# A change to a kernel

A Trainium2 kernel in raw Bass for eight cores. Each change is traced through the code before it is run; then its result is given, and at the end why.

## The inputs

From the reference program:

~~~python
D_MODEL = 1024
BATCH = 8
SEQ = 2048
DEPTH = 2
DEC_BATCH = 128
DEC_SEQ = 1
CHUNK = 128
D_A = D_MODEL
GMLP_HEADS = 4
GMLP_HEAD_DIM = D_A // GMLP_HEADS
D_B = D_MODEL
SSM_GROUP = 16
SSM_GROUPS = D_B // SSM_GROUP
SSM_STATE = 64
D_FF = 4 * D_MODEL
N_IN = 2 * D_A + D_B + 2 * D_MODEL
EPS = 1e-6
def setup_inputs(seed: int = 0) -> dict:
    key = jax.random.key(seed)
    ks = jax.random.split(key, 32)
    f32 = jnp.float32
    nrm = lambda k, shape, s: jax.random.normal(k, shape, f32) * s
    lam_im = jnp.tile(math.pi * jnp.arange(SSM_STATE, dtype=f32)[None, None, :], (DEPTH, SSM_GROUPS, 1))
    return {
        "x_prompt": nrm(ks[0], (BATCH, SEQ, D_MODEL), 1.0),
        "x_sample": nrm(ks[1], (DEC_BATCH, DEC_SEQ, D_MODEL), 1.0),
        "c_prompt": nrm(ks[2], (BATCH, D_MODEL), 1.0),
        "c_sample": nrm(ks[3], (DEC_BATCH, D_MODEL), 1.0),
        "state_ssm_re": nrm(ks[4], (DEPTH, DEC_BATCH, SSM_GROUPS, SSM_STATE), 0.5),
        "state_ssm_im": nrm(ks[5], (DEPTH, DEC_BATCH, SSM_GROUPS, SSM_STATE), 0.5),
        "w_ada": nrm(ks[6], (DEPTH, D_MODEL, 6 * D_MODEL), 0.5 * D_MODEL ** -0.5),
        "b_ada": nrm(ks[7], (DEPTH, 6 * D_MODEL), 0.01),
        "g_norm1": 1.0 + nrm(ks[8], (DEPTH, D_MODEL), 0.05),
        "g_norm2": 1.0 + nrm(ks[9], (DEPTH, D_MODEL), 0.05),
        "w_in": nrm(ks[10], (DEPTH, D_MODEL, N_IN), D_MODEL ** -0.5),
        "g_v": 1.0 + nrm(ks[11], (DEPTH, D_A), 0.05),
        "w_spatial": nrm(ks[12], (DEPTH, GMLP_HEADS, CHUNK, CHUNK), CHUNK ** -0.5),
        "b_spatial": 1.0 + nrm(ks[13], (DEPTH, GMLP_HEADS, CHUNK), 0.1),
        "lam_re": -0.5 * jnp.exp(nrm(ks[14], (DEPTH, SSM_GROUPS, SSM_STATE), 0.05)),
        "lam_im": lam_im,
        "log_dt": jax.random.uniform(ks[15], (DEPTH, SSM_GROUPS), f32, math.log(1e-3), math.log(1e-1)),
        "b_re": nrm(ks[16], (DEPTH, SSM_GROUPS, SSM_STATE, SSM_GROUP), (2 * SSM_GROUP) ** -0.5),
        "b_im": nrm(ks[17], (DEPTH, SSM_GROUPS, SSM_STATE, SSM_GROUP), (2 * SSM_GROUP) ** -0.5),
        "c_re": nrm(ks[18], (DEPTH, SSM_GROUPS, SSM_GROUP, SSM_STATE), (2 * SSM_STATE) ** -0.5),
        "c_im": nrm(ks[19], (DEPTH, SSM_GROUPS, SSM_GROUP, SSM_STATE), (2 * SSM_STATE) ** -0.5),
        "d_skip": nrm(ks[20], (DEPTH, D_B), 1.0),
        "w_glu": nrm(ks[21], (DEPTH, D_B, D_B), D_B ** -0.5),
        "b_glu": nrm(ks[22], (DEPTH, D_B), 0.01),
        "w_out": nrm(ks[23], (DEPTH, D_MODEL, D_MODEL), D_MODEL ** -0.5),
        "w_ff1": nrm(ks[24], (DEPTH, D_MODEL, D_FF), D_MODEL ** -0.5),
        "w_ff2": nrm(ks[25], (DEPTH, D_FF, D_MODEL), D_FF ** -0.5),
        "g_final": 1.0 + nrm(ks[26], (D_MODEL,), 0.05),
    }
~~~

## The kernel

This version passes the check below. Parts that the changes do not touch are left out, as marked.

~~~python
import numpy as np
import contextlib
import concourse.bass as bass
import concourse.mybir as mybir
from concourse.bass_utils import run_bass_kernel_spmd
F32 = mybir.dt.float32
BF16 = mybir.dt.bfloat16
I32 = mybir.dt.int32
AF = mybir.ActivationFunctionType
ALU = mybir.AluOpType
D = 1024
NT = 2064
# ... lines 13 to 16 left out
DEPTH = 2
# ... lines 18 to 20 left out
class Sig:
    def __init__(self, sem, seen):
        self.sem = sem
        self.n = 0
        self.seen = seen
        self.now = {}
    def one(self, key=None):
        self.n += 1
        self.now[key] = self.n
        return 1
    def dma(self, key=None):
        self.n += 16
        self.now[key] = self.n
        return 16
    def at(self, key):
        return self.seen[key] if self.seen else 1
class Eng:
# ... lines 38 to 40 left out
    def wait_ge(self, sig, value):
        if value > self.met.get(sig, 0):
            self.h.wait_ge(sig.sem, value)
            self.met[sig] = value
class Banks:
# ... lines 46 to 50 left out
    def take(self, e, sig, key):
# ... lines 52 to 56 left out
        self.user[b] = (sig, key)
        self.holding[key] = self.tiles[b]
        return self.tiles[b]
def advance(steps, n):
    for _ in range(n):
        next(steps, None)
# ... lines 63 to 88 left out
def build_once(seen):
# ... lines 90 to 127 left out
    tc_d = dscratch("tctab", [DEPTH, 8, 128, 2560], BF16)
# ... lines 129 to 148 left out
    bias_b = sb("bias_b", [128, 4, 128], BF16)
    msk = sb("msk", [128, 6], F32)
    s5c = sb("s5c", [128, 8, 32], F32)
    vss = sb("vss", [128, 2, 17], F32)
    vrs = sb("vrs", [128, 17], F32)
    WI = sb("WI", [16, 4, 16], BF16)
    chn = sb("chn", [128, 64], F32)
    smp = sb("smp", [128, 8, 16], F32)
    pst = [st.enter_context(nc.psum_tensor("ps%d" % i, [128, 512], F32)) for i in range(8)]
    nrm = [aux[:, 416 * i:416 * i + 416] for i in range(2)]
    tmp = [aux[:, 832 + 416 * i:1248 + 416 * i] for i in range(3)]
    aux_b = aux[:, 0:2048].bitcast(BF16)
    wsR = aux_b.rearrange("p (c h t) -> p c h t", c=16, h=2)
    KTx = aux_b.rearrange("p (s t m) -> p s t m", s=4, t=8)
    c_sb = aux[:, 0:136].rearrange("p (k n) -> p k n", n=17)
    vtm = x32[:, 0:8192].bitcast(BF16)
    sgb = x32[:, 0:8256].bitcast(BF16)
    Hst = x32[:, 8256:16448].bitcast(BF16).rearrange("p (g r a i w) -> p g r a i w", g=32, r=2, a=4, i=32)
    h0f = x32[:, 4096:5120]
    hT13 = x32[:, 5120:6144]
    hT24 = x32[:, 6144:7168]
    Ssm = x32[:, 7168:8192]
    GW = bB[:, 0:16384].rearrange("p (k t r m) -> p k t r m", k=8, t=8, r=2)
    vs32 = bB[0:16, 14448:16496].bitcast(F32)
    gv16 = bB[0:16, 12384:14432].bitcast(F32)
    h0b = hb[:, 0:1024].rearrange("p (g r t) -> p g r t", g=32, r=2)
    vs_bf = arena[0:16, 1536:2048].bitcast(BF16)
    E = [arena[:, 256 * i:256 * i + 256] for i in range(8)]
    Ec = [arena[:, 0:1024].rearrange("p (k i n) -> p i k n", k=4, i=4)[:, i, :, :] for i in range(4)]
    Ec += [t.rearrange("p (k n) -> p k n", k=4) for t in E[4:]]
    late_x = [x32[:, 13312 + 512 * i:13824 + 512 * i].rearrange("p (k n) -> p k n", k=8) for i in range(6)]
    late_h = [hb[:].bitcast(F32).rearrange("p (k n) -> p k n", k=8)[:, :, 624 + 64 * i:688 + 64 * i] for i in range(2)]
    late_a = [bA[:].bitcast(F32).rearrange("p (k n) -> p k n", k=8)[:, :, c:c + 64] for c in (832, 896, 960, 624, 688)]
    late_a.append(wsm[:].rearrange("p h t -> p (h t)").rearrange("p (k n) -> p k n", k=8))
    in_tb = [tb[:, 2 * i:2 * i + 2, :].rearrange("p a n -> p (a n)").bitcast(F32).rearrange("p (k n) -> p k n", k=8) for i in range(2)]
    B0 = [t.rearrange("p k (q h) -> p k q h", q=4) for t in late_x[0:2]]
    E0 = [t.rearrange("p k (q h) -> p k q h", q=4) for t in late_a[0:2] + in_tb + late_a[2:6]]
    slot_x = [x32[:, 13312 + 1024 * i:14336 + 1024 * i].bitcast(BF16).rearrange("p (k n) -> p k n", k=8) for i in range(2)]
    slot_arena = [arena[:, 1024 * i:1024 * i + 1024].bitcast(BF16).rearrange("p (k n) -> p k n", k=8) for i in range(2)]
    Ec0 = [arena[:].rearrange("p (k i n) -> p i k n", k=8, i=4)[:, i, :, :] for i in range(4)] + late_x[4:6] + late_h
    sigs = {}
    def sig(name):
        sigs[name] = Sig(st.enter_context(nc.semaphore(name)), seen.setdefault(name, {}))
        return sigs[name]
    mm_done = sig("mm_done")
    act_done = sig("act_done")
    dve_done = sig("dve_done")
    pool_done = sig("pool_done")
    const_ld = sig("const_ld")
    cs_ld = sig("cs_ld")
    car_ld = sig("car_ld")
    cast_ld = sig("cast_ld")
    x_ld = [sig("x_ld%d" % i) for i in range(5)]
    w_ld = [sig("w_ld%d" % i) for i in range(NWS)]
    lam_ld = sig("lam_ld")
    ac_st = sig("ac_st")
# ... lines 205 to 210 stand in the diff
    ws_ld = sig("ws_ld")
    gv_ld = sig("gv_ld")
    gv_st = sig("gv_st")
    ss_st = sig("ss_st")
    sp_st = sig("sp_st")
    xs_st = [sig("xs_st%d" % i) for i in range(5)]
    y_st = sig("y_st")
    banks = Banks(pst)
    pst_of = banks.holding
    kt_bank = {}
    block = st.enter_context(nc.Block())
    def xt(ti):
        t0, tn = TT[ti]
        return x32[:, 8 * t0:8 * t0 + 8 * tn].rearrange("p (k n) -> p k n", k=8)
    def bufk(b, k, t0, tn):
        return b[:, k * NT + t0:k * NT + t0 + tn]
    def place(k, lo, n):
        return bA[:, k * NT:k * NT + 2048].rearrange("p (b i c) -> p i b c", b=16, i=8)[:, lo:lo + n, :, :]
    def states_of(k, q):
        return Hst[:, 4 * k + q, :, :, :, :].rearrange("p r a i w -> p (r a) w i")
    def hcols(ti):
        return 384 if ti == 4 else 416
    AR, AI, CR, CI, A8R, A8I, ABR, ABI = (s5c[:, i, :] for i in range(8))
    LAST = {"S": 4, "V": 16, "U": 4, "GA": 4, "GB": 4, "GLU": 4, "OUT": 0, "fu0": 0}
    def u_units(half):
        blocks = range(4 * half, 4 * half + 4)
        return [(m, ti) for ti in (0, 1, 2) for m in blocks] + [(m, ti) for m in blocks for ti in (3, 4)]
    def half_units(name):
        return [(m, ti) for half in range(2) for ti in UP for m in range(4 * half, 4 * half + 4)]
    def wsrc(key):
        name, l, b = key
        c = slice(512 * b, 512 * b + 512)
        if name == "ada":
            return w_ada[l, :, c]
        if name in ("U", "V", "S", "GA", "GB"):
            base = {"U": 0, "V": 1024, "S": 2048, "GA": 3072, "GB": 4096}[name]
            return w_in[l, :, base + 512 * b:base + 512 * b + 512]
        if name == "GLU":
            return w_glu[l, :, c]
        if name == "OUT":
            return w_out[l, :, c]
        g = int(name[2])
        if name[:2] == "fu":
            return w_ff1[l, :, 1024 * g + 512 * b:1024 * g + 512 * b + 512]
        return w_ff2[l, 1024 * g:1024 * g + 1024, c]
    def freed(key):
        name, l, b = key
        if name == "ada":
            return ("mod", l, b)
        if name == "tc":
            return ("y", l, b, 4)
        if name == "V":
            return ("V", l, b, 16)
        return (name, l, 4 * b + 3, LAST.get(name, 4))
    @block.tensor
    def _(h):
# ... lines 267 to 521 left out
            g = int(name[2])
            for ti in UP:
                t0, tn = TT[ti]
                e.wait_ge(dve_done, dve_done.at(("fu%d" % g, l, 7, 0 if g == 0 else ti)))
                for m in range(4 * half, 4 * half + 4):
                    bank = banks.take(e, dve_done, (name, l, m, ti))
                    project(bank, s, m % 4, bA if g % 2 == 0 else bB, t0, tn, (name, l, m, ti))
        def ada_due():
            while SEQ[used[0]][0] == "ada":
                ada(*SEQ[used[0]][1:])
        first_norm_and_s()
        for l in range(DEPTH):
            states(l)
            for half in range(2):
                v_half(l, half)
                ada_due()
            for half in range(2):
                u_half(l, half)
                ada_due()
            for half in range(2):
                gate_half(l, "GA", half)
                ada_due()
            gate_half(l, "GB", 0)
            ada_due()
            s0 = kernel_of(l, 0)
            gate_half(l, "GB", 1)
            s5_out(l, s0)
            glu_half(l, 0)
            glu_half(l, 1)
            out_norm_and_fu0(l)
            for name in FFN[1:7]:
                for half in range(2):
                    (up_half if name[:2] == "fu" else down_half)(l, name, half)
                    ada_due()
            fd3_norm_and_s(l)
    def expand(h, out, in_, col):
        return h.activation(out=out, in_=in_, func=AF.Identity, scale=msk[:, col:col + 1])
    def coef_act(e, h, l):
        def sml(i):
            return arena[:, 96 * i:96 * i + 96]
        e.wait_ge(lam_ld, lam_ld.at(l))
        h.activation(out=sml(2), in_=sml(2), func=AF.Exp).then_inc(act_done.sem, act_done.one(("dt", l)))
        yield
        e.wait_ge(dve_done, dve_done.at(("lr", l)))
        h.activation(out=sml(5), in_=sml(3), func=AF.Exp).then_inc(act_done.sem, act_done.one(("er", l)))
        yield
        yield
        e.wait_ge(dve_done, dve_done.at(("ang", l)))
        h.activation(out=arena[:, 96 * 8:96 * 10], in_=arena[:, 96 * 8:96 * 10], func=AF.Sin, scale=6.28318).then_inc(
            act_done.sem, act_done.one(("sin", l)))
        yield
        yield
        e.wait_ge(dve_done, dve_done.at(("coef", l)))
        for i in range(4):
            h.dma_start(out=ac_d[l, :, i, :], in_=sml(12 + i)[0:64, 32:96]).then_inc(ac_st.sem, ac_st.dma(l))
        yield
# ... lines 578 to 588 stand in the diff
            if tau < 0:
                e.wait_ge(dve_done, dve_done.at(("bb", 0, 1)))
                G = (E0[5], E0[6])
            else:
                e.wait_ge(dve_done, dve_done.at(("wc", 0, 1, tau)))
                G = (E0[2], E0[3]) if tau % 2 == 0 else (E0[0], E0[1])
            for g2 in range(2):
# ... lines 596 to 607 stand in the diff
            e.wait_ge(dve_done, dve_done.at(("gw", 0, 1, tau)))
            G = (Ec0[6], Ec0[7]) if tau % 2 == 0 else (Ec0[2], Ec0[3])
            for g2 in range(2):
                for ri in range(2):
                    expand(h, GW[:, :, tau, ri, 64 * g2:64 * g2 + 64], G[ri], 4 + g2).then_inc(act_done.sem, act_done.one(("gw", 0, 1, tau)))
            yield
    def gen_act(e, h, l):
        n_out = [0]
        def stage_slot():
            i = n_out[0] % 2
            n_out[0] += 1
            if n_out[0] > 2:
                e.wait_ge(tab_st[i], tab_st[i].n)
            return i, aux_b[:, 1024 * i:1024 * i + 1024]
        e.wait_ge(dve_done, dve_done.at(("chn", l - 1)))
        e.wait_ge(act_done, act_done.at(("state", l - 1, 31)))
        h.dma_start(out=arena[:, 0:288], in_=lam_d[l]).then_inc(lam_ld.sem, lam_ld.dma(l))
        yield
        yield from coef_act(e, h, l)
        yield
        yield
        for part, hf in (("s", 0), ("c", 0), ("c", 1), ("s", 1)):
            cols = slice(256 * hf, 256 * hf + 256)
            if part == "s":
                if hf == 0:
                    e.wait_ge(ac_st, ac_st.at(l))
                    e.wait_ge(dve_done, dve_done.at(("powers", l)))
                else:
                    e.wait_ge(dve_done, dve_done.at(("gw", l, 1, 7)))
                    e.wait_ge(act_done, act_done.at(("gw", l, 1, 7)))
                for i, src in enumerate((Bre_d, Bim_d, Cre_d, Cim_d)):
                    h.dma_start(out=E[i], in_=src[l, :, cols]).then_inc(sin_ld.sem, sin_ld.dma((l, hf)))
                yield
                if hf:
                    yield
                for tau in range(-1, 9):
                    i, slot = stage_slot()
                    v = slot.rearrange("p (g r m) -> p g r m", g=16, r=2)
                    if tau < 0:
                        e.wait_ge(dve_done, dve_done.at(("bb", l, hf)))
                        G = (E[5], E[6])
                    else:
                        e.wait_ge(sin_ld, sin_ld.at((l, hf)))
                        e.wait_ge(dve_done, dve_done.at(("wc", l, hf, tau)))
                        G = (E[2], E[3]) if tau % 2 == 0 else (E[0], E[1])
                    for g2 in range(2):
                        for ri in range(2):
                            ins = expand(h, v[:, :, ri, 16 * g2:16 * g2 + 16], G[ri].rearrange("p (g h) -> p g h", g=16),
                                         g2 + (2 if ri == 1 and tau >= 0 else 0))
                            ins.then_inc(act_done.sem, act_done.one(("wc", l, hf, tau)))
                    e.wait_ge(act_done, act_done.at(("wc", l, hf, tau)))
                    base = 2304 if tau < 0 else 256 * tau
                    h.dma_start(out=tc_d[l, 4 * hf:4 * hf + 4, :, base:base + 256].rearrange("k p n -> p k n"),
                                in_=slot.rearrange("p (k n) -> p k n", k=4)).then_inc(tab_st[i].sem, tab_st[i].dma(("tc", l)))
                    yield
            else:
                if hf == 0:
                    e.wait_ge(dve_done, dve_done.at(("wc", l, 0, 8)))
                    e.wait_ge(act_done, act_done.at(("wc", l, 0, 8)))
# ... lines 667 to 669 left out
                for g in range(8):
                    src = ac_d[l:l + 1, 8 * g + 4 * hf:8 * g + 4 * hf + 4, :, :].rearrange("o k i n -> o (k i n)")
                    h.dma_start(out=arena[16 * g:16 * g + 16, 0:1024], in_=src.to_broadcast([16, 1024])).then_inc(cin_ld.sem, cin_ld.dma((l, hf)))
                for i, src in enumerate((Brc_d, Bic_d)):
                    h.dma_start(out=E[4 + i], in_=src[l, :, cols]).then_inc(cin_ld.sem, cin_ld.dma((l, hf)))
                yield
                yield
                for tau in range(8):
                    e.wait_ge(dve_done, dve_done.at(("gw", l, hf, tau)))
                    G = (Ec[6], Ec[7]) if tau % 2 == 0 else (Ec[2], Ec[3])
                    i, slot = stage_slot()
                    v = slot.rearrange("p (k r m) -> p k r m", k=4, r=2)
# ... lines 682 to 685 left out
                    h.dma_start(out=gw_d[4 * hf:4 * hf + 4, :, 256 * tau:256 * tau + 256].rearrange("k p n -> p k n"),
                                in_=slot.rearrange("p (k n) -> p k n", k=4)).then_inc(tab_st[i].sem, tab_st[i].dma("gw"))
                    yield
    def gen_dve(e, h, l, parts):
# ... lines 690 to 715 left out
        def coefficients():
# ... lines 717 to 780 left out
            dve_done.now["powers", l] = dve_done.n
        for part, hf in parts:
# ... lines 783 to 785 left out
            elif part == "s":
# ... lines 787 to 799 left out
                dve_done.now["wc", l, hf, 0] = dve_done.n
                yield
                yield
                for tau in range(1, 9):
                    (sr, si), (o_r, o_i) = ((v[2], v[3]), (v[0], v[1])) if tau % 2 else ((v[0], v[1]), (v[2], v[3]))
                    e.wait_ge(act_done, act_done.at(("wc", l, hf, tau - 2)))
                    last()
                    cmul(o_r, o_i, sr, si, f[0], f[1], v[4], v[7], ("wc", l, hf, tau))
# ... lines 808 to 835 left out
    def _(h):
# ... lines 837 to 866 left out
        def norm_root(N, order, j):
# ... lines 868 to 872 left out
            if j == 0 and N[0] == "n1" and N[1]:
                for i in range(2):
                    e.wait_ge(tab_st[i], tab_st[i].at(("tc", 1)))
# ... lines 876 to 892 left out
        def up_evac(name, l, m, ti):
            t0, tn = TT[ti]
            e.wait_ge(mm_done, mm_done.at((name, l, m, ti)))
            slot = tb_slot((name, l, m, ti))
            done(h.activation(out=slot[:, 0:tn], in_=pst_of[name, l, m, ti][:, 0:tn], func=AF.Relu), (name, l, m, ti))
# ... lines 898 to 915 left out
        def v_stage(l):
            if l == 0:
                own(("wc", 0, 1, 8))
                e.wait_ge(dve_done, dve_done.at(("wc", 0, 1, 8)))
            before = None
            for cb in range(2):
                for i in range(17):
# ... lines 923 to 930 left out
                    else:
                        e.wait_ge(dve_done, dve_done.at(("wc", l, 1, 8)))
                        for j in range(2):
                            e.wait_ge(tab_st[j], tab_st[j].at(("tc", l)))
                        done(h.activation(out=vs32[:, c], in_=p[0:16, :], func=AF.Gelu_apprx_tanh), ("vg", l, cb, i))
                        done(h.activation(out=vs_bf[:, c], in_=p[0:16, :], func=AF.Gelu_apprx_tanh), ("vgb", l, cb))
                    act_done.now["V", l, cb, i] = act_done.n
# ... lines 938 to 952 left out
        def u_stage(l):
            for half in range(2):
                scaled_matrices(l, half, 0)
                for m, ti in u_units(half):
# ... lines 957 to 960 left out
                    slot = tb_slot(("U", l, m, ti))
                    done(h.activation(out=slot[:, 0:tn], in_=pst_of["U", l, m, ti][:, 0:tn], func=AF.Gelu_apprx_tanh), ("U", l, m, ti))
        def state_copy(l, i):
            now = arena[:, 0:512] if i % 2 == 0 else arena[:, 1536:2048]
            e.wait_ge(dve_done, dve_done.at(("taken", l, i) if i < 31 else ("state", l, 31)))
            done(h.activation(out=Hst[:, :, :, :, i, :].rearrange("p g r a w -> p (g r a) w"), in_=now.rearrange("p (n w) -> p n w", w=2), func=AF.Copy),
                 ("state", l, i))
        def ga_stage(l):
            for n, (m, ti) in enumerate(half_units("GA")):
                if n >= 9 and n % 3 == 0:
                    state_copy(l, n // 3 - 3)
                t0, tn = TT[ti]
                e.wait_ge(mm_done, mm_done.at(("GA", l, m, ti)))
                slot = tb_slot(("GA", l, m, ti))
                done(h.activation(out=slot[:, 0:tn], in_=pst_of["GA", l, m, ti][:, 0:tn], func=AF.Sigmoid), ("GA", l, m, ti))
        def gb_half(l, half):
            for n, (m, ti) in enumerate(half_units("GB")[20 * half:20 * half + 20]):
                if n % 2:
                    state_copy(l, 11 + 10 * half + n // 2)
                t0, tn = TT[ti]
                e.wait_ge(mm_done, mm_done.at(("GB", l, m, ti)))
                done(h.activation(out=bufk(sgb, m, t0, tn), in_=pst_of["GB", l, m, ti][:, 0:tn], func=AF.Sigmoid), ("GB", l, m, ti))
        def kernel_evac(l, k):
            e.wait_ge(mm_done, mm_done.at(("kt", l, k)))
            e.wait_ge(pool_done, pool_done.at(("zero", l)))
            for q in range(4):
                p = slice(32 * q, 32 * q + 32)
                done(h.activation(out=KTx[p, k % 4, 1:8, 32 * q:32 * q + 32], in_=kt_bank[l, k][p, 32:256].rearrange("p (t m) -> p t m", t=7),
                                  func=AF.Copy), ("kt", l, k))
        def s5_out(l):
            for k in range(8):
                for b in (3, 2, 1, 0):
                    e.wait_ge(mm_done, mm_done.at(("y", l, k, b)))
                    done(h.activation(out=place(k, 2 * b, 2), in_=pst_of["z", l, k, b][:].rearrange("p (i b c) -> p i b c", i=2, b=16),
                                      func=AF.Gelu_apprx_tanh), ("z", l, k, b))
                    if b == 3 and 0 < k < 7:
                        kernel_evac(l, k + 1)
                e.wait_ge(mm_done, mm_done.at(("y", l, k, 4)))
                done(h.activation(out=bA[:, k * NT + 2048:k * NT + 2064], in_=pst_of["zs", l, k][:, 256:272], func=AF.Gelu_apprx_tanh),
                     ("zs", l, k))
        def glu_stage(l):
            for m, ti in half_units("GLU"):
                t0, tn = TT[ti]
                e.wait_ge(mm_done, mm_done.at(("GLU", l, m, ti)))
                slot = tb_slot(("GLU", l, m, ti))
                done(h.activation(out=slot[:, 0:tn], in_=pst_of["GLU", l, m, ti][:, 0:tn], func=AF.Sigmoid,
                                  bias=vec_sb[:, l, 72 + m:73 + m]), ("GLU", l, m, ti))
        def between(N, order, after):
            norm_a(N, order, 0)
            for j in range(4):
                norm_squares(N, order, j + 1)
                norm_b(N, order, j)
                if j < 3:
                    norm_root(N, order, j + 1)
            after(order[0])
            norm_root(N, order, 4)
            norm_b(N, order, 4)
            for ti in order[1:]:
                after(ti)
        h.dma_start(out=arena[:, 0:288], in_=lam_d[0]).then_inc(lam_ld.sem, lam_ld.dma(0))
        for to, src in ((late_x[0], Bre_d), (late_x[1], Bim_d), (in_tb[0], Cre_d), (in_tb[1], Cim_d)):
            h.dma_start(out=to.rearrange("p k n -> p (k n)"), in_=src[0]).then_inc(sin_ld.sem, sin_ld.dma((0, 1)))
        for i, src in enumerate((Brc_d, Bic_d)):
            h.dma_start(out=late_x[4 + i].rearrange("p k n -> p (k n)"), in_=src[0]).then_inc(cin_ld.sem, cin_ld.dma((0, 1)))
        e.wait_ge(cs_ld, cs_ld.at("cs"))
        done(h.activation(out=cs_bf[:], in_=c_sb, func=AF.Silu), "cs")
        advance(coef_act(e, h, 0), 20)
        N = ("n1", 0)
# ... lines 1029 to 1035 stand in the diff
        norm_squares(N, UP, 1)
        advance(for_features, 1)
        norm_root(N, UP, 1)
        norm_b(N, UP, 1)
        advance(for_features, 2)
        norm_squares(N, UP, 2)
        advance(for_features, 1)
        norm_root(N, UP, 2)
        advance(for_features, 1)
        norm_b(N, UP, 2)
        norm_squares(N, UP, 3)
        advance(for_states, 2)
# ... lines 1048 to 1054 stand in the diff
        advance(for_states, 3)
        for l in range(DEPTH):
            states(l)
            v_stage(l)
            u_stage(l)
            ga_stage(l)
            gb_half(l, 0)
            kernel_evac(l, 0)
            gb_half(l, 1)
            kernel_evac(l, 1)
            state_copy(l, 31)
            s5_out(l)
            glu_stage(l)
            gen = gen_act(e, h, l + 1) if l + 1 < DEPTH else iter(())
            advance(gen, 1)
            between(("n2", l), DOWN, lambda ti, l=l: fu0_evac(l, ti))
            n = 0
            for name in FFN[1:7]:
                for m, ti in half_units(name):
                    if name[:2] == "fu":
                        up_evac(name, l, m, ti)
                    if n % 4 == 2:
                        advance(gen, 1)
                    n += 1
            advance(gen, 40)
            if l + 1 < DEPTH:
                between(("n1", l + 1), UP, lambda ti, l=l: s_evac(l + 1, ti))
            else:
                N = ("fin", DEPTH)
                norm_squares(N, UP, 0)
                for j in range(3):
                    norm_squares(N, UP, j + 1)
                    norm_root(N, UP, j)
                norm_squares(N, UP, 4, 0, 4)
                norm_root(N, UP, 3)
                norm_squares(N, UP, 4, 4, 8)
                norm_root(N, UP, 4)
    @block.vector
    def _(h):
        e = Eng(h)
        def last():
            e.wait_ge(dve_done, dve_done.n)
        def own(key):
            e.wait_ge(dve_done, dve_done.at(key))
        def done(ins, key=None):
            ins.then_inc(dve_done.sem, dve_done.one(key))
        def tt(out, in0, in1, op, key=None):
            done(h.tensor_tensor(out=out, in0=in0, in1=in1, op=op), key)
        def modulation(l, b):
            m0 = 4 * b
            e.wait_ge(mm_done, mm_done.at(("mod", l, b)))
            tt(mod[:, m0:m0 + 4, :], pst_of["mod", l, b][:, 0:68].rearrange("p (m n) -> p m n", n=17),
               vec_sb[:, l, m0:m0 + 4].unsqueeze(2).to_broadcast([128, 4, 17]), ALU.add, ("mod", l, b))
            if b in (2, 3, 8, 9):
                g0 = 48 + m0 - 8 if b < 4 else 56 + m0 - 32
                last()
# ... lines 1111 to 1113 left out
        def norm(N, order, j):
# ... lines 1115 to 1131 left out
            dve_done.now["nd", N, ti] = dve_done.n
        def final_unit(ti, k):
# ... lines 1134 to 1138 left out
            dve_done.now["nd", N, ti] = dve_done.n
        def final(l):
            for ti in UP:
                for m in range(8):
                    resid_unit("fd3", l, 40, m, ti)
                    if ti == 4:
                        resid_samples("fd3", l, m, m + 1)
                        dve_done.now["fd3", l, m, 4] = dve_done.n
# ... lines 1147 to 1170 left out
        def s_evac(ti, m0=0, m1=8):
            t0, tn = TT[ti]
            if ti == 3:
                e.wait_ge(act_done, act_done.at(("wc", 0, 1, -1)))
            if ti == 4:
                own(("wc", 0, 1, 8))
                e.wait_ge(act_done, act_done.at(("wc", 0, 1, 7)))
# ... lines 1178 to 1194 left out
        def scan(l):
# ... lines 1196 to 1204 left out
            def products(now, n):
                last()
                tt(arena[:, 512:1536].rearrange("p (c g b) -> p c g b", c=2, b=8)[:, :, :, 0:n],
                   now.rearrange("p g r b -> p (g r) b")[:, :, 0:n].unsqueeze(1).to_broadcast([128, 2, 64, n]),
                   adv[:].rearrange("p c g r -> p c (g r)").unsqueeze(3).to_broadcast([128, 2, 64, n]), ALU.mult)
            e.wait_ge(act_done, act_done.at(("Q", l, 7, 2)))
            for i in range(2):
                e.wait_ge(tab_st[i], tab_st[i].at(("tc", l)))
# ... lines 1213 to 1257 left out
            for i in range(31):
                now, then = H2[i % 2], H2[(i + 1) % 2]
                products(now, 8)
# ... lines 1261 to 1318 left out
        def u_half(l, half, chain):
# ... lines 1320 to 1322 left out
            for n, (m, ti) in enumerate(units):
# ... lines 1324 to 1327 left out
                if n % 5:
                    advance(chain, 1)
            u_gated(l, n_tb[0] - 1, *units[-1])
        n_tb = [0]
        def ga_half(l, half, chain):
            for m, ti in half_units("GA")[20 * half:20 * half + 20]:
# ... lines 1334 to 1338 left out
                advance(chain, 1)
# ... lines 1340 to 1347 left out
                     ("ktd", l, k))
        def glu_stage(l):
            units = half_units("GLU")
            n0 = n_tb[0]
            for n in range(42):
                if n < 40:
                    m, ti = units[n]
                    t0, tn = TT[ti]
                    s = tb[:, (n0 + n) % 4, 0:tn]
                    e.wait_ge(act_done, act_done.at(("GLU", l, m, ti)))
                    tt(s, bufk(bA, m, t0, tn), s, ALU.mult, ("zg", l, n))
                if 1 <= n < 41:
                    m, ti = units[n - 1]
                    t0, tn = TT[ti]
                    s = tb[:, (n0 + n - 1) % 4, 0:tn]
                    own(("zg", l, n - 1))
                    tt(s, s, bufk(sgb, m, t0, tn), ALU.mult, ("zb", l, n - 1))
                if n >= 2:
                    m, ti = units[n - 2]
                    t0, tn = TT[ti]
                    s = tb[:, (n0 + n - 2) % 4, 0:tn]
                    own(("zb", l, n - 2))
                    tt(bufk(bB, m, t0, tn), bufk(bB, m, t0, tn), s, ALU.add, ("GLU", l, m, ti))
            n_tb[0] += 40
        def up_unit(name, l, m, ti):
            t0, tn = TT[ti]
            s = tb[:, n_tb[0] % 4, 0:tn]
            n_tb[0] += 1
            e.wait_ge(act_done, act_done.at((name, l, m, ti)))
            tt(bufk(bA if name in ("fu0", "fu2") else bB, m, t0, tn), s, s, ALU.mult, (name, l, m, ti))
        def fu0_tile(l, ti):
            for m in range(8):
                up_unit("fu0", l, m, ti)
        def between(N, order, before, after):
            before(order[0])
            before(order[1])
            norm(N, order, 0)
            before(order[2])
            norm(N, order, 1)
            before(order[3])
            norm(N, order, 2)
            before(order[4])
            norm(N, order, 3)
            after(order[0])
            norm(N, order, 4)
            for ti in order[1:]:
                after(ti)
        done(h.memset(ones_m[:], 1.0 / 1024.0))
        done(h.memset(vss[:], 1.0))
        done(h.memset(epsb[:], EPS), "ones")
        N = ("n1", 0)
        advance(gen_dve(e, h, 0, [("a", 0)]), 20)
        for_states, for_features = gen_dve(e, h, 0, [("s", 1)]), gen_dve(e, h, 0, [("c", 1)])
        advance(for_states, 4)
        advance(for_features, 2)
        e.wait_ge(const_ld, const_ld.at("all"))
# ... lines 1404 to 1410 stand in the diff
        norm(N, UP, 1)
        advance(for_features, 1)
        s_evac(0, 4, 8)
# ... lines 1414 to 1420 stand in the diff
        norm(N, UP, 4)
        s_evac(3)
        advance(for_states, 3)
        s_evac(4)
        for l in range(DEPTH):
            later = list(range(4, 12)) if l == 0 else [10, 11]
            def mod_due():
                if later:
                    modulation(l, later.pop(0))
            states(l)
            sample_states(l)
            mask_matrices(l)
            chain = scan(l)
            advance(chain, 33)
            mod_due()
            advance(chain, 33)
            mod_due()
            v_finish(l)
            u_half(l, 0, chain)
            mod_due()
            u_half(l, 1, chain)
            mod_due()
            ga_half(l, 0, chain)
            mod_due()
            ga_half(l, 1, chain)
            mod_due()
            advance(chain, 30)
            mod_due()
            mod_due()
            kernel_diag(l, 0)
            advance(chain, 1000)
            for k in range(1, 8):
                kernel_diag(l, k)
            glu_stage(l)
            between(("n2", l), DOWN, lambda ti: resid_tile("OUT", l, 16, ti), lambda ti: fu0_tile(l, ti))
            gen = gen_dve(e, h, l + 1, [("a", 0), ("s", 0), ("c", 0), ("c", 1), ("s", 1)]) if l + 1 < DEPTH else iter(())
            later = list(range(10)) if l + 1 < DEPTH else []
            n = 0
            for name in FFN[1:7]:
                for i, (m, ti) in enumerate(half_units(name)):
                    if name[:2] == "fu":
                        up_unit(name, l, m, ti)
                    else:
                        resid_unit(name, l, 40, m, ti)
                        if ti == 4:
                            resid_samples(name, l, m, m + 1)
                    if n and n % 4 == 0:
                        advance(gen, 1)
                    n += 1
                    if i % 20 == 19 and later:
                        modulation(l + 1, later.pop(0))
            advance(gen, 40)
            if l + 1 < DEPTH:
                between(("n1", l + 1), UP, lambda ti: resid_tile("fd3", l, 40, ti), lambda ti: None)
            else:
                final(l)
    @block.gpsimd
    def _(h):
        e = Eng(h)
        def tt(out, in0, in1, op, key=None):
            e.wait_ge(pool_done, pool_done.n)
            h.tensor_tensor(out=out, in0=in0, in1=in1, op=op).then_inc(pool_done.sem, pool_done.one(key))
        def load(n):
            key = SEQ[n]
            s = n % NWS
            if n >= NWS:
                e.wait_ge(mm_done, mm_done.at(freed(SEQ[n - NWS])))
            name, l, b = key
            if key == ("S", 0, 1):
                e.wait_ge(x_ld[1], x_ld[1].at("first"))
            if key == ("V", 0, 0):
                e.wait_ge(x_ld[3], x_ld[3].at("first"))
# ... lines 1493 to 1498 stand in the diff
            for j in range(2):
                h.dma_start(out=wts[:, s, 4 * j:4 * j + 4, :], in_=w[:, 4 * j:4 * j + 4, :]).then_inc(w_ld[s].sem, w_ld[s].dma(key))
        def mixing_bias(l):
            if l:
                e.wait_ge(dve_done, dve_done.at(("mix", l - 1, 7, 4)))
            h.dma_start(out=bias_b[:].rearrange("p h t -> p (h t)"), in_=bsp[l].to_broadcast([128, 512])).then_inc(
                cast_ld.sem, cast_ld.dma(("bias", l)))
        def advanced_samples(l):
            v = lambda t: t.rearrange("p (g r t) -> p g r t", g=32, r=2)
            bc = lambda f: f.unsqueeze(2).unsqueeze(3).to_broadcast([128, 32, 2, 16])
            e.wait_ge(h0_ld, h0_ld.at(l))
            e.wait_ge(dve_done, dve_done.at(("powers", l)))
            e.wait_ge(mm_done, mm_done.at(("Q", l, 0, 0)))
            tt(v(hT13), v(h0f), bc(AR), ALU.mult)
            tt(v(hT24), v(h0f), bc(AI), ALU.mult)
            tt(v(h0f)[:, :, 0, :], v(hT13)[:, :, 0, :], v(hT24)[:, :, 1, :], ALU.subtract)
            tt(v(h0f)[:, :, 1, :], v(hT13)[:, :, 1, :], v(hT24)[:, :, 0, :], ALU.add, ("hT", l))
        def after_issue(key):
            name, l, b = key
            if key == ("V", l, 0):
                mixing_bias(l)
                advanced_samples(l)
            if key == ("GA", l, 1):
                e.wait_ge(mm_done, mm_done.at(("mix", l, 7, 4)))
                h.memset(aux_b, 0.0).then_inc(pool_done.sem, pool_done.one(("zero", l)))
            if key == ("tc", l, 1):
                e.wait_ge(mm_done, mm_done.at(("GB", l, 7, 4)))
                h.dma_start(out=hb[:, 0:1024], in_=h0_d[l]).then_inc(h0b_ld.sem, h0b_ld.dma(l))
        load(0)
        load(1)
        h.dma_start(out=tmask[:], in_=tmask_d).then_inc(cast_ld.sem, cast_ld.dma("mask"))
        for n in range(2, len(SEQ)):
            load(n)
            after_issue(SEQ[n])
    @block.sync
    def _(h):
        e = Eng(h)
        xT3, xs3, yT3 = (t.rearrange("(k p) n -> p k n", p=128) for t in (xT, xs_d, yT))
        def cols(t3, ti):
            t0, tn = TT[ti]
            return t3[:, :, t0:t0 + tn]
        h.dma_start(out=c_sb, in_=cT.rearrange("(k p) n -> p k n", p=128)).then_inc(cs_ld.sem, cs_ld.dma("cs"))
        h.dma_start(out=xt(0), in_=cols(xT3, 0)).then_inc(x_ld[0].sem, x_ld[0].dma("first"))
        for o, i in ((vec_sb[:], vecs.rearrange("l p n -> p l n")), (msk[:], msk_d), (ident[:], ident_d), (gfin_sb[:], gfin)):
            h.dma_start(out=o, in_=i).then_inc(const_ld.sem, const_ld.dma("all"))
        e.wait_ge(ac_st, ac_st.at(0))
        e.wait_ge(dve_done, dve_done.at(("powers", 0)))
        for g in range(8):
            src = ac_d[0:1, 8 * g:8 * g + 8, :, :].rearrange("o k i n -> o (k i n)")
            h.dma_start(out=arena[16 * g:16 * g + 16, :], in_=src.to_broadcast([16, 2048])).then_inc(car_ld.sem, car_ld.dma(0))
        e.wait_ge(w_ld[1], w_ld[1].at(("S", 0, 0)))
        h.dma_start(out=xt(1), in_=cols(xT3, 1)).then_inc(x_ld[1].sem, x_ld[1].dma("first"))
        e.wait_ge(w_ld[2], w_ld[2].at(("S", 0, 1)))
# ... lines 1552 to 1559 stand in the diff
            if l:
                e.wait_ge(mm_done, mm_done.at(("fd3", l - 1, 7, 4)))
                for i in range(2):
                    e.wait_ge(tab_st[i], tab_st[i].at("gw"))
                h.dma_start(out=GW.rearrange("p k t r m -> p k (t r m)"), in_=gw_d.rearrange("k p n -> p k n")).then_inc(gw_ld.sem, gw_ld.dma(l))
                e.wait_ge(act_done, act_done.at(("wsR", l - 1, 1, 15)))
            else:
                e.wait_ge(dve_done, dve_done.at(("wc", 0, 1, 8)))
            h.dma_start(out=wsm[:], in_=wsT[l].rearrange("h s t -> s h t")).then_inc(ws_ld.sem, ws_ld.dma(l))
            e.wait_ge(dve_done, dve_done.at(("nd", ("n1", l), 4)))
            if l:
                for i in range(5):
                    e.wait_ge(xs_st[i], xs_st[i].at(l - 1))
            h.dma_start(out=h0f, in_=h0_d[l]).then_inc(h0_ld.sem, h0_ld.dma(l))
            e.wait_ge(mm_done, mm_done.at(("ssm", l, 3)))
            h.dma_start(out=gv16, in_=gvb[l]).then_inc(gv_ld.sem, gv_ld.dma(l))
            e.wait_ge(dve_done, dve_done.at(("ssm", l, 3)))
            h.dma_start(out=ss_o[l], in_=Ssm).then_inc(ss_st.sem, ss_st.dma(l))
            e.wait_ge(dve_done, dve_done.at(("vs32", l)))
            h.dma_start(out=gv_o[l], in_=vs32).then_inc(gv_st.sem, gv_st.dma(l))
            e.wait_ge(dve_done, dve_done.at(("chn", l)))
            h.dma_start(out=sp_o[l], in_=chn[:]).then_inc(sp_st.sem, sp_st.dma(l))
            src = xs3 if l else xT3
            e.wait_ge(mm_done, mm_done.at(("y", l, 7, 4)))
            for ti in (4, 3):
                h.dma_start(out=xt(ti), in_=cols(src, ti)).then_inc(x_ld[ti].sem, x_ld[ti].dma(("x", l)))
            e.wait_ge(dve_done, dve_done.at(("GLU", l, 7, 4)))
            for ti in (2, 1, 0):
                h.dma_start(out=xt(ti), in_=cols(src, ti)).then_inc(x_ld[ti].sem, x_ld[ti].dma(("x", l)))
            if l + 1 < DEPTH:
                for ti in UP:
                    e.wait_ge(dve_done, dve_done.at(("x", "fd3", l, 4) if ti == 4 else ("fd3", l, 7, ti)))
                    h.dma_start(out=cols(xs3, ti), in_=xt(ti)).then_inc(xs_st[ti].sem, xs_st[ti].dma(l))
        for ti in UP:
            for half in ((0, 1) if ti == 4 else (1,)):
                k0 = 4 * half if ti == 4 else 0
                e.wait_ge(dve_done, dve_done.at(("yo", ti, half)))
                h.dma_start(out=cols(yT3, ti)[:, k0:4 * half + 4, :], in_=xt(ti)[:, k0:4 * half + 4, :]).then_inc(y_st.sem, y_st.dma((ti, half)))
        for s in [y_st, gv_st, ss_st, sp_st]:
            e.wait_ge(s, s.n)
    for name, s in sigs.items():
        seen[name] = s.now
    st.close()
    return nc
_NC_CACHE = {}
def _order():
    p = np.arange(128)
    return (p % 16) * 8 + p // 16
def _host_inputs(inp):
    f = np.float32
    g = lambda n: np.asarray(inp[n], dtype=f)
    x_prompt, x_sample = g("x_prompt"), g("x_sample")
    c_prompt, c_sample = g("c_prompt"), g("c_sample")
    b_ada, g1, g2, dsk, bglu, gv = g("b_ada"), g("g_norm1"), g("g_norm2"), g("d_skip"), g("b_glu"), g("g_v")
    ws, bs = g("w_spatial"), g("b_spatial")
    tok = _order()
    vecs = np.zeros((DEPTH, 128, 96), f)
# ... lines 1617 to 1681 left out
~~~

## The check

Each version is built for the chip and then run in the instruction-level simulator with its race detector on. The run must end, and the outputs must be finite and agree with the reference within bounds. A version can fail by a data race, a semaphore race, a deadlock, NaN or inf, wrong values, a read of memory that it has not written, or a refusal by the build. The simulator fills memory that was never written with NaN and refuses most reads of bytes that still belong to an earlier tile.

## Change 1, to the kernel above

~~~diff
--- before.py
+++ after.py
@@ -205,6 +205,7 @@
     sin_ld = sig("sin_ld")
     cin_ld = sig("cin_ld")
     tab_st = [sig("tab_st%d" % i) for i in range(4)]
+    late_st = sig("late_st")
     gw_ld = sig("gw_ld")
     h0_ld = sig("h0_ld")
     h0b_ld = sig("h0b_ld")
@@ -578,11 +579,11 @@
     def first_act_s(e, h):
         for tau in range(-1, 9):
             i = (tau + 1) % 2
-            slot = slot_x[i] if tau < 2 else slot_arena[i]
+            slot = slot_x[i] if tau < 1 else slot_arena[i]
             v = slot.rearrange("p k (q r m) -> p k q r m", q=4, r=2)
-            if tau > 0:
+            if tau > 2:
                 e.wait_ge(tab_st[i], tab_st[i].n)
-            if tau == 2:
+            if tau == 1:
                 e.wait_ge(dve_done, dve_done.at(("gw", 0, 1, 7)))
                 e.wait_ge(act_done, act_done.at(("gw", 0, 1, 7)))
             e.wait_ge(sin_ld, sin_ld.at((0, 1)))
@@ -596,12 +597,10 @@
                 for ri in range(2):
                     expand(h, v[:, :, :, ri, 16 * g2:16 * g2 + 16], G[ri], g2 + (2 if ri == 1 and tau >= 0 else 0)).then_inc(
                         act_done.sem, act_done.one(("wc", 0, 1, tau)))
-            e.wait_ge(act_done, act_done.at(("wc", 0, 1, tau)))
-            base = 2304 if tau < 0 else 256 * tau
-            h.dma_start(out=tc_d[0, :, :, base:base + 256].rearrange("k p n -> p k n"), in_=slot).then_inc(
-                tab_st[i].sem, tab_st[i].dma(("tc", 0)))
-            if tau < 2:
-                tab_st[i].now["x"] = tab_st[i].n
+            if tau > 0:
+                e.wait_ge(act_done, act_done.at(("wc", 0, 1, tau)))
+                h.dma_start(out=tc_d[0, :, :, 256 * tau:256 * tau + 256].rearrange("k p n -> p k n"), in_=slot).then_inc(
+                    tab_st[i].sem, tab_st[i].dma(("tc", 0)))
             yield
     def first_act_c(e, h):
         for tau in range(8):
@@ -1029,7 +1028,7 @@
         norm_a(N, UP, 0)
         e.wait_ge(const_ld, const_ld.at("all"))
         for_states, for_features = first_act_s(e, h), first_act_c(e, h)
-        advance(for_states, 3)
+        advance(for_states, 2)
         advance(for_features, 1)
         norm_b(N, UP, 0)
         advance(for_features, 2)
@@ -1048,7 +1047,7 @@
         norm_root(N, UP, 3)
         norm_b(N, UP, 3)
         norm_squares(N, UP, 4)
-        advance(for_states, 1)
+        advance(for_states, 2)
         norm_root(N, UP, 4)
         advance(for_states, 1)
         norm_b(N, UP, 4)
@@ -1404,7 +1403,6 @@
         for b in range(4):
             modulation(0, b)
         norm(N, UP, 0)
-        advance(for_states, 1)
         advance(for_features, 2)
         s_evac(0, 0, 4)
         advance(for_features, 1)
@@ -1414,7 +1412,7 @@
         advance(for_features, 2)
         norm(N, UP, 2)
         s_evac(1)
-        advance(for_states, 1)
+        advance(for_states, 2)
         norm(N, UP, 3)
         s_evac(2)
         advance(for_states, 1)
@@ -1493,6 +1491,7 @@
             if name == "tc":
                 for i in range(2):
                     e.wait_ge(tab_st[i], tab_st[i].at(("tc", l)))
+                e.wait_ge(late_st, late_st.at("x"))
                 h.dma_start(out=wts[:, s, :, :].rearrange("p k n -> p (k n)")[:, 0:2560], in_=tc_d[l, b]).then_inc(w_ld[s].sem, w_ld[s].dma(key))
                 return
             w = wsrc(key).rearrange("(k p) n -> p k n", p=128)
@@ -1552,8 +1551,10 @@
         h.dma_start(out=xt(2), in_=cols(xT3, 2)).then_inc(x_ld[2].sem, x_ld[2].dma("first"))
         e.wait_ge(x_ld[2], x_ld[2].at("first"))
         h.dma_start(out=xt(3), in_=cols(xT3, 3)).then_inc(x_ld[3].sem, x_ld[3].dma("first"))
-        for i in range(2):
-            e.wait_ge(tab_st[i], tab_st[i].at("x"))
+        for i, base in ((0, 2304), (1, 0)):
+            e.wait_ge(act_done, act_done.at(("wc", 0, 1, i - 1)))
+            h.dma_start(out=tc_d[0, :, :, base:base + 256].rearrange("k p n -> p k n"), in_=slot_x[i]).then_inc(late_st.sem, late_st.dma("x"))
+        e.wait_ge(late_st, late_st.at("x"))
         e.wait_ge(dve_done, dve_done.at(("gw", 0, 1, 7)))
         h.dma_start(out=xt(4), in_=cols(xT3, 4)).then_inc(x_ld[4].sem, x_ld[4].dma("first"))
         for l in range(DEPTH):
~~~

### Trace

1. Hunks in order.
 - A new semaphore `late_st` is created.
 - In `first_act_s`, `slot_x` serves `tau < 1` instead of `tau < 2`. The `tab_st` wait starts at `tau > 2`. The wait on `("gw", 0, 1, 7)` moves from tau 2 to tau 1.
 - The ACT store remains only for `tau > 0`, and the key "x" on `tab_st` disappears.
 - The ACT advances of `for_states` become 2, 2, 2, 1, 3.
 - The DVE advances lose the 1 after `norm(N, UP, 0)`, and the 1 after `s_evac(1)` becomes 2.
 - Pool's "tc" load also waits on `late_st`.
 - SP issues the stores of tau -1 and tau 0 and waits for both before loading `xt(4)`.

2. `late_st`. SP adds 16 for i = 0 and 16 for i = 1, both under "x", so `at("x")` is 32 in the final build; in the first build `seen` is empty and `at` returns 1. The Trainium skill's DMA page warns that with two DMAs on one semaphore an intermediate count proves nothing about either one. Here both waiters (SP and Pool) ask for 32, the full total, and there is no third increment, so 32 means both transfers have landed. Nothing clears it, so the l = 1 loads on Pool pass the same value.

3. Table coverage. `tc_d[0]` has 2560 columns. Tau 1 to 8 write 256·tau, covering 256 to 2304. SP writes 2304 to 2560 from `slot_x[0]` (i = 0, waiting for wc -1) and 0 to 256 from `slot_x[1]` (i = 1, waiting for wc 0). In `first_act_s`, tau -1 has i = 0 and tau 0 has i = 1, so the source slots match. The ranges are disjoint and complete. Shapes are [128, 8, 256] bf16 on both sides, plain copies on an HWDGE queue. Pool waits for `tab_st[0]`, `tab_st[1]` and `late_st` before reading.

4. Slots by hand.
 - tau -1: `slot_x[0]`, x32 13312 to 14336. It overlays `late_x[0:2]`, the B inputs, and the unchanged wait on `("bb", 0, 1)` precedes it.
 - tau 0: `slot_x[1]`, 14336 to 15360 (`late_x[2:4]`), which no printed name loads.
 - tau 1: i = 0, `slot_arena[0]`, no `tab_st` wait, first use.
 - tau 2: i = 1, `slot_arena[1]`, first use.
 - tau 3: i = 0, waits for `tab_st[0].n` = 16, which is tau 1's store.
 - tau 8: i = 1, waits for 48 from tau 2, 4, 6.
 Totals are 64 on each semaphore at `("tc", 0)`.
 Is the arena free at tau 1? It holds `Ec0[0:4]`, read by DVE and by ACT up to gw 7. Both waits now stand at tau 1, and tau 2 follows on the same queue. Before the scan reuses the arena, DVE waits on `tab_st[i].at(("tc", l))`. The arena is covered at both ends.

5. ACT's own gw wait could hang if gw 7 were issued later on the same queue. `for_features` on ACT advances 1, 2, 1, 2, 1, 1 = 8, one per tau, all before the `advance(for_states, 2)` that follows `norm_squares(N, UP, 3)`. `for_states` does tau -1, 0 first; then tau 1, 2; then 3, 4; then 5; then 6, 7, 8. That is 10 steps for 10 values. The gw wait lands at the same place in the stream as before, when tau 2 carried it there.

6. DVE steps. Lines 787 to 799 are left out. Printed are two yields after wc 0 and eight tau steps. Since `s_evac(4)` needs `own(("wc", 0, 1, 8))` after 10 advances in total, tau 1 falls in advance 3 at the latest. The initial 4 advances therefore do tau 1 and 2, the 2 after `s_evac(1)` do tau 3 and 4, the 1 after `s_evac(2)` does tau 5, and the last 3 do tau 6 to 8. The total is 4 + 2 + 1 + 3 = 10, unchanged.

7. Is there a wait cycle? DVE's tau step waits on act wc tau-2.
 - tau 1, 2 need act -1, 0: ACT's first advances. These need only bb, wc 0 and `sin_ld`, which come early.
 - ACT tau 1, 2 need dve wc 1, 2 and gw 7. DVE features advance 2, 2, 1, 1, 2 = 8, all before `norm(N, UP, 2)`, as before.
 - DVE tau 3, 4 need act wc 1, 2, which ACT issues after `norm_b(N, UP, 2)` and `norm_squares(N, UP, 3)`. The earlier version's DVE also waited for act wc 2 at this spot, and ACT issued it at the same place, so no new edge arises.
 - ACT tau 3, 4 come after `norm_squares(N, UP, 4)` and need dve wc 3, 4, finished before `norm(N, UP, 3)`.
 - DVE tau 5 needs act wc 3, which now stands behind `norm_squares(N, UP, 4)`. This edge is new. Could those squares need DVE work that comes after tau 5? The next DVE work is `norm(N, UP, 4)`, which itself consumes those squares; so they cannot depend on it or on anything later. `x_ld[4]` is looked at next.
 - ACT tau 5 needs dve wc 5, ahead of DVE's `norm(N, UP, 4)`. DVE tau 6, 7, 8 need act 4, 5, 6; ACT 6, 7, 8 need dve 6, 7, 8. These alternate without a loop.

8. SP. The `xt(4)` load needs act wc 0 (early), its own stores and dve gw 7. None needs x tile 4, so `norm_squares(N, UP, 4)` is not held in a cycle. `act_done` targets rise from wc -1 to wc 0, and the ACT expands write before their increments, so the stores read finished slots.

9. Overwrite by `xt(4)`, x32 13312 to 16512. `slot_x` readers are the two SP stores, closed by `e.wait_ge(late_st, late_st.at("x"))`. `late_x[4:6]` (`Ec0[4:6]`) are DVE operands, closed by the gw 7 wait. Tau 1 no longer uses x32, so loading without waiting for tau 1 is sound.

10. Lifetimes stretched on the E0 buffers. `E0[0:2]` lie in bA columns 1664 and up (tile 4). `s_evac(4)` waits for own wc 8 and act wc 7, the last odd tau. `E0[5:7]` in tile 3 are read at tau -1, and `s_evac(3)` waits for it. `E0[2:4]` in tb are read at tau 8, and `v_stage` waits for own wc 8. DVE tau 3 overwrites `E0[0:2]` only after act wc 1. All closed.

11. Removed key "x" on `tab_st`: its only printed reader was the SP loop that the diff replaces. Unprinted readers cannot be judged.

12. Weighing: the riskiest new access is the SP read of `slot_x` against the `xt(4)` load over the same bytes, closed by the full 32-count wait on `late_st`. The one new cross-engine edge, DVE tau 5 behind ACT's fourth-tile squares, closes by step 7. No fault was found, so the forecast is a pass, with residual risk in the left-out generator and norm lines.

Verdict before the run: it passes the check (chance of passing: 89 in 100).

### Result

The version passed the check. It also gave the right result on a Trainium2 chip.

## Why change 1 passed

A near version deadlocked:

~~~text
DeadlockException: Deadlock detected!
simulate(): machine quiescent with 5 timeline(s) still parked — deadlock:
  Core 0: DVE waits for ACT, ACT waits for DVE.
  Core 0: DVE is stuck at I-19286 (EventSemaphore, just before kernel.py:694): act_done (Sem101) is 38 and must be >= 110. ACT I-15336 (Activation, kernel.py:559) would add 1, but comes 1 instruction after I-15335, where ACT is stuck; 1720 more instructions would add to it.
[cut]
~~~

From that version to this one:

~~~diff
--- before.py
+++ after.py
@@ -1044,9 +1044,9 @@
         norm_b(N, UP, 2)
         norm_squares(N, UP, 3)
-        advance(for_states, 3)
+        advance(for_states, 2)
         norm_root(N, UP, 3)
         norm_b(N, UP, 3)
         norm_squares(N, UP, 4)
-        advance(for_states, 1)
+        advance(for_states, 2)
         norm_root(N, UP, 4)
         advance(for_states, 1)
@@ -1404,5 +1404,4 @@
             modulation(0, b)
         norm(N, UP, 0)
-        advance(for_states, 1)
         advance(for_features, 2)
         s_evac(0, 0, 4)
@@ -1414,5 +1413,5 @@
         norm(N, UP, 2)
         s_evac(1)
-        advance(for_states, 1)
+        advance(for_states, 2)
         norm(N, UP, 3)
         s_evac(2)
~~~

Two generators, stepped separately on ACT and DVE, must stay in an order without a cycle. DVE's tau step waits with `e.wait_ge(act_done, act_done.at(("wc", l, hf, tau - 2)))`, so tau 3 waits for ACT's tau 1. Change 1 puts ACT's tau 1 after `norm_squares(N, UP, 3)`, because it now writes `slot_arena[0]` and first waits for `("gw", 0, 1, 7)` from DVE.

The near version kept `advance(for_states, 1)` right after DVE's `norm(N, UP, 0)`. After four advances that step is tau 3. DVE stopped there before `advance(for_features, 2)`, so later feature steps, gw 7 included, were never issued. ACT waited for DVE. The message fits: DVE holds for `act_done` 110 at 38, and ACT is stuck one instruction ahead of an Activation at the `expand` line, with `expand` called only from the state and feature steps. DVE's tau 1 and 2 had passed, so ACT's tau -1 and 0 were done. Tau 1's four increments end at 110, so at 38 ACT had not reached it. That leaves a feature step, whose wait is `e.wait_ge(dve_done, dve_done.at(("gw", 0, 1, tau)))`, though the message does not print it.

Removing the early advance and using `advance(for_states, 2)` after `s_evac(1)` puts tau 3 behind all eight feature steps. The other differing lines, ACT's 3 and 1 becoming 2 and 2, move only ACT's tau 3; its tau 1 stays where it was, so they do not touch this cycle. In the kernel before the change, ACT's first `advance(for_states, 3)` issued tau 1 early and protected the same DVE line. The rule, from the code and the message: a wait must not precede, on its own queue, work that its producer needs.

The trace in hindsight. The forecast was right. Step 7 decided it, with the advance counts of steps 5 and 6, which recount to 8 and 10.

Step 7's "so no new edge arises" is false. DVE tau 3's wait on act wc 1 did move: ACT formerly issued wc 1 in its first `advance(for_states, 3)`, now after `norm_squares(N, UP, 3)`. It is harmless, since tau 4 already waited there for the later wc 2. The trace compared only that one and did not say why the early DVE advance had to go. Step 12's "The one new cross-engine edge" is false for the same reason, and it also leaves out Pool's new wait on `late_st`, which step 1 lists.

Step 6 rested on left-out generator lines, inferred from the total of ten; step 11 on unprinted readers. The result shows that neither of these, nor step 7's squares of tile 4, hid a fault; a pass alone does not prove step 6's mapping of advances to tau, but the near version's target of 110, far beyond ACT's 38, agrees with it.

To carry over. When a change delays one engine's step of an interleaved generator, list every step of the other engine that waits for it, and check that each stands after the work that the delayed step itself, and everything ahead of it on its own queue, waits for.
